# A change to a kernel

A Trainium2 kernel in raw Bass. Each change is traced through the code before it is run; then its result is given, and at the end why.

## The inputs

From the reference program:

~~~python
D_MODEL = 2048
BATCH = 1
SEQ = 512
DEPTH = 1
SB_HEADS = 16
SB_HEAD_DIM = 64
SB_WIDTH = SB_HEADS * SB_HEAD_DIM
SB_BLOCK = 128
RWKV_HEADS = 16
RWKV_HEAD_DIM = 64
RWKV_WIDTH = RWKV_HEADS * RWKV_HEAD_DIM
DECAY_LORA = 64
ICLR_LORA = 64
GATE_LORA = 160
N_SHIFT_MIX = 6
GN_EPS = 64e-5
IN_COLS = 3 * SB_WIDTH + 4 * RWKV_WIDTH + 2 * D_MODEL
IN_SPLITS = (SB_WIDTH, 2 * SB_WIDTH, 3 * SB_WIDTH,
             3 * SB_WIDTH + RWKV_WIDTH, 3 * SB_WIDTH + 2 * RWKV_WIDTH,
             3 * SB_WIDTH + 3 * RWKV_WIDTH, 3 * SB_WIDTH + 4 * RWKV_WIDTH,
             3 * SB_WIDTH + 4 * RWKV_WIDTH + D_MODEL)
PEER_HEADS = 8
PEER_TOPK = 16
N_KEYS = 128
N_EXPERTS = N_KEYS * N_KEYS
PEER_KEY_DIM = 256
PEER_CHUNK = 128
PLE_DIM = 256
LN_EPS = 1e-5
DEEPNORM_ALPHA = (2 * DEPTH) ** 0.25
DEEPNORM_BETA = (8 * DEPTH) ** -0.25
kernel_name = 'hybrid_stickbreak_rwkv7_peer_block'
~~~

The reference program's inputs, by name, type and shape:

~~~text
x: float32 [1, 512, 2048]
p: float32 [1, 1, 512, 256]
w_in: float32 [1, 2048, 11264]
rwkv_mu: float32 [1, 6, 1024]
rwkv_w0: float32 [1, 1024]
rwkv_w_lora1: float32 [1, 1024, 64]
rwkv_w_lora2: float32 [1, 64, 1024]
rwkv_a0: float32 [1, 1024]
rwkv_a_lora1: float32 [1, 1024, 64]
rwkv_a_lora2: float32 [1, 64, 1024]
rwkv_g_lora1: float32 [1, 1024, 160]
rwkv_g_lora2: float32 [1, 160, 1024]
rwkv_k_k: float32 [1, 1024]
rwkv_k_a: float32 [1, 1024]
rwkv_r_k: float32 [1, 16, 64]
rwkv_lnx_w: float32 [1, 1024]
rwkv_lnx_b: float32 [1, 1024]
w_up_a: float32 [1, 1024, 2048]
w_up_b: float32 [1, 1024, 2048]
w_o: float32 [1, 2048, 2048]
ln1_w: float32 [1, 2048]
ln1_b: float32 [1, 2048]
peer_w_q: float32 [1, 2048, 2048]
peer_sub_keys: float32 [1, 2, 128, 128]
peer_u: float32 [1, 16384, 2048]
peer_v: float32 [1, 16384, 2048]
ple_w_gate: float32 [1, 2048, 2048]
ple_w_proj: float32 [1, 256, 2048]
ln2_w: float32 [1, 2048]
ln2_b: float32 [1, 2048]
~~~

## The kernel

This version passes the check below. Parts that the changes do not touch are left out, as marked.

~~~python
import itertools
import math
from contextlib import ExitStack
import concourse.bass as bass
from concourse import mybir
P = 128
T = 512
D = 2048
KT = D // P
NB = T // P
IN_COLS = 11264
F32 = mybir.dt.float32
# ... lines 13 to 17 left out
def semaphores(nc, ctx, prefix):
    made = []
    def sem(name):
        made.append(nc.alloc_semaphore(prefix + name))
        return made[-1]
# ... lines 23 to 29 left out
        self.sem, self.first, self.names = eng_sem, first, names.split()
# ... lines 31 to 36 left out
        self.eng, self.steps, self.turn, self.n = eng, steps, turn, 0
# ... lines 38 to 44 left out
class Setup:
    def __init__(self, pool, sem):
        self.pool, self.sem, self.n = pool, sem, 0
    def step(self, ins):
        self.n += 1
        ins.then_inc(self.sem, 1)
        self.pool.wait_ge(self.sem, self.n)
    def fill(self, tile, value):
        self.step(self.pool.memset(tile, value))
    def keep(self, tile, op, pattern, channel, fill, base=0):
        self.step(self.pool.affine_select(out=tile, in_=tile, compare_op=op, fill=fill, base=base,
                                          pattern=pattern, channel_multiplier=channel))
    def identity(self, ident):
        self.fill(ident[:, :], 0.0)
        self.keep(ident[:, :], ALU.not_equal, [[-1, P]], 1, 1.0)
def split(act, dve, part, whole, hi, lo, done):
    if part == "hi":
        return act.activation(hi, whole, ACT.Copy).then_inc(done, 1)
    return dve.tensor_tensor(lo, whole, hi.bitcast(F32), ALU.subtract).then_inc(done, 1)
def product(pe, out, lhs, rhs, first, last):
    for n, (a, b) in enumerate(((0, 0), (0, 1), (1, 0))):
        mm = pe.matmul(out, lhs[a], rhs[b], start=(first and n == 0), stop=(last and n == 2))
    return mm
LATE = KT
IN_SCAN = 4
EARLY = IN_COLS // P - 2 * LATE
TURNED = EARLY + 16
# ... lines 72 to 79 left out
    b, half = TURNED + h // 2, slice(h % 2 * (D // 8), (h % 2 + 1) * (D // 8))
# ... lines 81 to 83 left out
def project_in(nc, x, w_in, proj_t, expert_u, turned_d, xt):
    GW = 256
    NQ = EARLY
    Q = 4
# ... lines 88 to 90 left out
    with ExitStack() as ctx:
        sem = semaphores(nc, ctx, "a_")
        def sb(name, shape, dt=F32):
            return ctx.enter_context(nc.sbuf_tensor("a_" + name, shape, dt))
        ident = sb("ident", [P, P])
# ... lines 96 to 98 left out
        raw = [sb(f"raw{u}", [P, KT, GW]) for u in range(2)]
        w = [[sb(f"w{s}{r}", [P, KT, P], F32R) for r in range(4)] for s in range(2)]
        ob = [sb(f"ob{u}", [P, 2, T]) for u in range(2)]
        ps = ctx.enter_context(nc.psum_tensor("a_ps", [P, 8, T], F32))
# ... lines 103 to 105 left out
        raw_in = [sem(f"raw_in{u}") for u in range(2)]
        hi_done, lo_done, blocks_done = sem("hi_done"), sem("lo_done"), sem("blocks_done")
        out_done = [sem("out_act"), sem("out_dve")]
        stored = [sem(f"stored{u}") for u in range(2)]
# ... lines 110 to 130 left out
            def store(g, u, dst):
                for o in out_done:
                    sp.wait_ge(o, g + 3)
                sp.dma_start(dst, ob[u][:, :, :]).then_inc(stored[u], 16)
# ... lines 135 to 179 left out
            def step(q, i, s, more):
                pe.wait_ge(lo_done, q + 1)
                pe.wait_ge(out_done[s % 2], i * 2 + (s // 2 + 1))
                for k in range(KT):
                    mm = product(pe, ps[:, s, :], [w[h][s][:, k, :] for h in range(2)],
                                 [xt[h][:, k, :] for h in range(2)], k == 0, k == KT - 1)
                mm.then_inc(blocks_done, 1)
            looped(pe, lambda: pe.sem_inc(blocks_done, 4), step)
        def halves(eng, part, copy, done):
# ... lines 189 to 207 left out
            def step(q, i, s, more):
                if more:
                    part_of(q + 2, i + (s + 2) // 4, (s + 2) % 4)
                if s % 2 == odd:
                    eng.wait_ge(stored[s // 2], i * 16 + 16)
                    eng.wait_ge(blocks_done, q + 5)
                    copy(ob[s // 2][:, s % 2, :], ps[:, s, :]).then_inc(out_done[odd], 1)
                if odd:
                    eng.wait_ge(u_in[s % 2], i * 128 + 64 * (s // 2 + 1))
                    eng.wait_ge(u_stored[s % 2], i * 32 + 16 * (s // 2 + 1))
                    for c in range(Q):
                        turn(eng, u_turn[s % 2][:, Q * c:Q * c + Q, :], u_raw[s % 2], c).then_inc(u_turned, 1)
# ... lines 220 to 225 left out
            halves(dve, "lo", nc.vector.tensor_copy, lo_done)
class Late:
    KQ, Q = 4, KT // 4
    def __init__(self, sb, sem, w_in, proj_t, xt, banks, first, blocks, loads, halves):
        self.xt, self.banks, self.first, self.blocks = xt, banks, first, blocks
        self.pieces, self.RR, self.WR = blocks * self.Q, loads, halves
        self.raw = [sb(f"raw{r}", [P, self.KQ, P]) for r in range(self.RR)]
        self.half = [[sb(f"half{h}{r}", [P, self.KQ, P], F32R) for r in range(self.WR)] for h in range(2)]
        self.ob = sb("ob", [P, T])
        self.raw_in = [sem(f"raw_in{r}") for r in range(self.RR)]
        self.hi, self.lo, self.used, self.kept, self.stored = (
            sem(n) for n in ("piece_hi", "piece_lo", "piece_used", "late_kept", "late_stored"))
        self.wv = w_in.rearrange("o (q k p) (n c) -> n q p (o k) c", p=P, c=P, k=self.KQ)
        self.pv = proj_t.rearrange("(b p) t -> b p t", p=P)
    def load(self, queue, i):
        if i >= self.RR:
            queue.wait_ge(self.lo, i - self.RR + 1)
        queue.dma_start(self.raw[i % self.RR][:, :, :], self.wv[self.first + i // self.Q, i % self.Q])\
             .then_inc(self.raw_in[i % self.RR], 16)
    def store(self, queue, n):
        queue.wait_ge(self.kept, n + 1)
        queue.dma_start(self.pv[self.first + n], self.ob[:, :]).then_inc(self.stored, 16)
    def finish(self, queue):
        queue.wait_ge(self.stored, 16 * self.blocks)
    def upper(self, act, i):
        act.wait_ge(self.raw_in[i % self.RR], 16 * (i // self.RR + 1))
# ... lines 252 to 271 stand in the diff
        if q == 0 and n >= 2:
            pe.wait_ge(self.kept, n - 1)
        for k in range(self.KQ):
            d = self.KQ * q + k
            mm = product(pe, self.banks[n % 2], [self.half[h][i % self.WR][:, k, :] for h in range(2)],
                         [z[:, d, :] for z in self.xt], d == 0, d == KT - 1)
        mm.then_inc(self.used, 1)
L = 64
NC = T // L
# ... lines 281 to 285 left out
PARAMS = ["rwkv_w0", "rwkv_a0", "rwkv_k_k", "rwkv_k_a", "rwkv_r_k", "rwkv_lnx_w", "rwkv_lnx_b"]
DECAY = -math.exp(-0.5)
def rwkv_prepare(nc, proj_t, rwkv_mu, vecs, w_lora1, w_lora2, a_lora1, a_lora2, g_lora1, g_lora2,
# ... lines 289 to 291 left out
    with ExitStack() as ctx:
        def sb(name, shape, dt=F32):
            return ctx.enter_context(nc.sbuf_tensor("b_" + name, shape, dt))
        sem = semaphores(nc, ctx, "b_")
        ident = sb("ident", [P, P])
# ... lines 297 to 299 left out
        rows = sb("rows", [(6 + len(PARAMS)) * MB, P])
# ... lines 301 to 323 left out
        wide = sb("wide", [P, 6, T])
# ... lines 325 to 327 left out
        vt = sb("vt", [L, NC, P])
        dec = sb("dec", [P, MB, NC])
        ps = ctx.enter_context(nc.psum_tensor("b_ps", [P, 8, T], F32))
# ... lines 331 to 334 left out
        late = Late(sb, sem, w_in, proj_t, xt, [ps[:, 6 + n, :] for n in range(2)], EARLY, LATE, 3, 4)
        u_moved = sem("u_moved")
        FIRST = 4
        AFTER = {"lora": 4, "gate": 2, "square": 2, "bonus": 2, "turned": 1}
# ... lines 339 to 465 left out
            def pieces(m, name):
                for i in pieces_of(m, name):
                    late.multiply(pe, i)
# ... lines 469 to 500 left out
        def _(act):
# ... lines 502 to 513 left out
            def pieces(m, *names):
                for name in names:
                    for i in pieces_of(m, name):
                        late.upper(act, i)
            for m in range(MB):
# ... lines 519 to 546 left out
                for g in range(2):
                    ins = act.copy(wide[:, 4 + g, :], ps[:, g, :])
                c.mark("bk_copied", ins)
                act.wait_ge(s["pe"], pe_.at(m, "v_turned"))
                for g in range(2):
                    ins = act.copy(vt[:, 4 * g:4 * g + 4, :].rearrange("p b j -> p (b j)"), ps[0:64, 2 + g, :])
                c.mark("v_copied", ins)
        @block.vector
        def _(dve):
            def par(n, m):
                return col[:, n, m:m + 1]
            def ch3(t):
                return t.rearrange("p (c l) -> p c l", l=L)
# ... lines 560 to 569 stand in the diff
                dve.wait_ge(c_in[u], 16 * (m // 2 + 1))
                c.then("diff", dve.tensor_tensor(dif[:, 0, :], zin[:, u, 0, 0:T], zin[:, u, 0, 1:], ALU.subtract))
                if m >= 2:
                    dve.wait_ge(s["pe"], p1pe.at(m - 2, "lora"))
                for j in range(3):
                    ins = dve.scalar_tensor_tensor(x3[:, u, j, :], dif[:, 0, :], par(3 + j, m), zin[:, u, 0, 1:],
# ... lines 576 to 582 stand in the diff
                dve.wait_ge(z_in[u], 48 * (m // 2 + 1))
                c.then("diff", dve.tensor_tensor(dif[:, :, :], zin[:, u, :, 0:T], zin[:, u, :, 1:], ALU.subtract))
                if m >= 1:
                    dve.wait_ge(s["pe"], pe_.at(m - 1, "v_turned"))
                for j, dst in enumerate((r, k, v)):
                    ins = dve.scalar_tensor_tensor(dst[:, :], dif[:, j, :], par(j, m), zin[:, u, j, 1:],
                                                   ALU.mult, ALU.add)
                c.then("shift", ins)
                c.mark("kk_raw", dve.tensor_scalar(kk[:, :], k[:, :], par(8, m), None, ALU.mult))
                pieces(m, "gate")
                dve.wait_ge(s["act"], ac_.at(m, "log_decay"))
                c.then("cum", dve.tensor_tensor_scan(cum[:, :], restart[:, :, :].rearrange("p c l -> p (c l)"),
                                                     lw[:, :], 0.0, ALU.mult, ALU.add))
                c.mark("cum_prev", dve.tensor_tensor(cumx[:, :], cum[:, :], lw[:, :], ALU.subtract))
                c.then("k_part", dve.tensor_scalar(k2[:, :], av[:, :], par(9, m), ka1[:, m:m + 1], ALU.mult, ALU.add))
# ... lines 598 to 617 left out
                c.mark("decay_end", dve.tensor_copy(dec[:, m, :], ch3(e_in[:, :])[:, :, L - 1]))
                dve.wait_ge(s["pe"], pe_.at(m, "bonus_sum"))
                c.mark("bonus", dve.tensor_tensor(bon[:, :], ps[:, 3, :], v[:, :], ALU.mult))
                pieces(m, "turned")
                if m >= 1:
                    dve.wait_ge(s["st_gm"], 96 * m)
                for half in range(2):
                    dve.wait_ge(s["pe"], pe_.at(m, f"chunks{half}"))
                    for e in range(2):
                        c.mark(f"masked{2 * half + e}", dve.tensor_tensor(
                            gm[:, 4 * half:4 * half + 4, e, :],
# ... lines 629 to 635 stand in the diff
        self.at = sb("at", [P, L, L])
        self.wt = sb("wt", [P, L, L])
        self.prod = sb("prod", [P, L * L // 4])
        self.a_in, self.row, self.stored = sem("a_in"), sem("row"), sem("wt_stored")
    def load(self, queue):
        queue.dma_start(self.at[:, :, :], self.gx_d).then_inc(self.a_in, 16)
    def store(self, sp):
        sp.wait_ge(self.row, 2 * L)
# ... lines 644 to 666 stand in the diff
        def sb(name, shape, dt=F32):
            return ctx.enter_context(nc.sbuf_tensor("s_" + name, shape, dt))
        sem = semaphores(nc, ctx, "s_")
        xg = [sb(f"xg{u}", [P, MB, 2, 2 * L]) for u in range(R)]
        gb = [sb(f"gb{u}", [P, 2, MB, HD]) for u in range(R)]
        vk = [sb(f"vk{u}", [P, 2, 2, MB, HD]) for u in range(R)]
        wt = [sb(f"wt{u}", [P, MB, L]) for u in range(R)]
        xs, us = sb("xs", [P, MB, HD]), sb("us", [P, MB, HD])
        ys = [sb(f"ys{u}", [P, MB, HD]) for u in range(2)]
        ident = sb("ident", [P, P])
        dec = sb("dec", [P, MB, NC])
        ps = ctx.enter_context(nc.psum_tensor("s_ps", [P, 8, T], F32))
        MH = MB // 2
        X, S = (ps[:, n:n + 2, 0:T // 2].rearrange("p h (m j) -> p h m j", j=HD) for n in (0, 4))
        U = X
        late = Late(sb, sem, w_in, proj_t, xt, [ps[:, 2 + n, :] for n in range(2)], IN_COLS // P - IN_SCAN, IN_SCAN, 3, 4)
# ... lines 683 to 686 left out
        const, dec_in, zeroed, kept = sem("const"), sem("dec_in"), sem("zeroed"), sem("kept")
# ... lines 688 to 694 left out
        def rows(e):
            return slice(64 * e, 64 * e + 64)
        def heads(half):
            return range(MH * half, MH * (half + 1))
        def part(half):
# ... lines 700 to 712 left out
            def load(c):
                u = c % R
                if c >= R:
                    sp.wait_ge(pe_.sem, pe_.at(c - R, "y"))
                sp.dma_start(xg[u][:, :, :, :], xg_d[c]).then_inc(x_in[u], 16)
                for e in range(2):
                    sp.dma_start(vk[u][rows(1 - e), e], vk_d[c, rows(1 - e)]).then_inc(x_in[u], 16)
                for e in range(2):
                    sp.dma_start(wt[u][rows(e), :, :], wv[c, e]).then_inc(rest_in[u], 16)
                sp.dma_start(gb[u][:, :, :, :], gb_d[c]).then_inc(rest_in[u], 16)
# ... lines 723 to 735 left out
        def _(pe):
# ... lines 737 to 741 left out
            for c in range(NC):
# ... lines 743 to 767 left out
                if c == 0:
                    pe.wait_ge(kept, 2 * R)
                each(range(MB), lambda m, e: pe.matmul(
                    S[rows(e), m // MH, m % MH, :], vk[u][:, e, 1, m, :], vk[u][:, e, 0, m, :], start=m % MH == 0, stop=False,
                    skip_group_check=True))
                for half in range(2):
# ... lines 774 to 777 left out
                    each(heads(half), lambda m, e: pe.matmul(
                        S[rows(e), m // MH, m % MH, :], gb[u][rows(e), 1, m, :], us[rows(e), m, :], start=False, stop=True,
                        skip_group_check=True)).then_inc(pe_.sem, 1)
                each(range(MB), lambda m, e: pe.matmul(
                    Y[rows(e), m, :], gb[u][rows(e), 0, m, :], us[rows(e), m, :], start=False, stop=True,
                    skip_group_check=True)).then_inc(pe_.sem, 1)
                late.multiply(pe, 2 * c + 1)
        @block.scalar
        def _(act):
            for i in range(AHEAD):
                late.upper(act, i)
            for c in range(NC):
# ... lines 790 to 794 left out
                for i in range(2 * c + AHEAD, min(2 * c + AHEAD + 2, late.pieces)):
                    late.upper(act, i)
# ... lines 797 to 799 left out
                t.mark("y", act.copy(ys[c % 2][:, :, :], Y[:, :, :]))
        @block.vector
        def _(dve):
            for e in range(2):
                dve.memset(vk[0][rows(e), e, 0, :, :], 0.0).then_inc(zeroed, 1)
            dve.wait_ge(const, 2)
            for u in range(R):
                for e in range(2):
                    dve.tensor_copy(vk[u][rows(e), e, 1, :, :],
# ... lines 809 to 815 stand in the diff
                t.mark("x0", dve.tensor_copy(xs[:, part(0), :], X[:, 0, :, :]))
                dve.wait_ge(pe_.sem, pe_.at(c, "u0"))
                t.mark("u0", dve.tensor_copy(us[:, part(0), :], U[:, 0, :, :]))
                after = vk[(c + 1) % R]
                for half in range(2):
                    dve.wait_ge(pe_.sem, pe_.at(c, f"s{half}"))
                    for e in range(2):
                        t.mark(f"state{half}{e}", dve.tensor_tensor(
# ... lines 824 to 833 stand in the diff
    at0 = [sum(width[:j]) for j in range(NB)]
# ... lines 835 to 879 stand in the diff
                for n in range(3):
                    sp.dma_start(qkv[p % 2][:, n, :], pv[n * MB + p]).then_inc(qkv_in[p % 2], 16)
            def store(p):
                for e in range(2):
                    sp.wait_ge(copied[e], p + 1)
                sp.dma_start(at_d[p], oc[p % 2][:, :]).then_inc(out_stored[p % 2], 16)
            load(0)
            for i in range(RR):
                late.load(sp, i)
            load(1)
            for i in range(RR, PIECES):
                late.load(sp, i)
# ... lines 892 to 908 stand in the diff
                sp.wait_ge(out_stored[b], 16 * (NPAIR // 2))
            late.finish(sp)
            sp.wait_ge(u_moved, 64 * 2 * (MOVED - MOVED_BESIDE_RWKV))
# ... lines 912 to 1067 stand in the diff
GATE_A, GATE_B = 7 * MB, 7 * MB + KT
def finish_and_mix(nc, y_d, cols_d, bonus_d, gate_d, proj_t, at_d, yb2, w_up_a, w_up_b, w_o, ctx_mixed, ctx_next):
    GB, GW, G = 2, 256, D // 256
    AHEAD, SLOTS, OPEN_B, BANKS, TURN_AT = 5, 8, 3, 6, 6
# ... lines 1072 to 1075 left out
    MERGED = units.index((1, 0))
    with ExitStack() as ctx_rows:
        y, sq, gate, bonus = (ctx_rows.enter_context(nc.sbuf_tensor("m_" + n, [P, MB, T], F32))
                              for n in ("y", "sq", "gate", "bonus"))
    mixed = [ctx_mixed.enter_context(nc.sbuf_tensor(f"mixed_{p}", [P, KT, T], F32R)) for p in ("hi", "lo")]
    at2 = [ctx_next.enter_context(nc.sbuf_tensor(f"m_at{p}", [P, MB, T], F32R)) for p in range(2)]
    next_w = [[z[:, MB // 2 * u:MB // 2 * (u + 1), :] for u in range(2)] for z in at2]
    raw_ring = [ctx_next.enter_context(nc.sbuf_tensor(f"m_raw{q}", [P, MB * GW], F32)) for q in range(3)]
    raw = [z[:, :].rearrange("p (k c) -> p k c", c=GW) for z in raw_ring]
# ... lines 1085 to 1087 left out
    with ExitStack() as ctx:
        def sb(name, shape, dt=F32):
            return ctx.enter_context(nc.sbuf_tensor("m_" + name, shape, dt))
        sem = semaphores(nc, ctx, "m_")
        ident = sb("ident", [P, P])
# ... lines 1093 to 1098 left out
        ps = ctx.enter_context(nc.psum_tensor("m_ps", [P, 8, T], F32))
        const, col_in, bonus_in, gate_in = sem("const"), sem("col_in"), sem("bonus_in"), sem("gate_in")
        y_in = [sem(f"y_in{n}") for n in range(NB)]
        centre_ = Steps(sem("centred"), 0, "sum mean centre")
# ... lines 1103 to 1105 left out
        turned, scaled, out, yb_hi, yb_lo = sem("turned"), sem("scaled"), sem("out"), sem("yb_hi"), sem("yb_lo")
# ... lines 1107 to 1109 left out
        raw_in = [sem(f"raw_in{q}") for q in range(3)]
        ga_in, gb_in = [sem(f"ga_in{u}") for u in range(SLOTS)], [sem(f"gb_in{u}") for u in range(OPEN_B)]
        next_hi, next_lo = sem("next_hi"), sem("next_lo")
        made, ga_open, gb_open, ga_gated, gb_gated, summed, mixed_hi, mixed_lo = (
            sem(n) for n in ("made", "ga_open", "gb_open", "ga_gated", "gb_gated", "summed", "mixed_hi", "mixed_lo"))
# ... lines 1115 to 1303 left out
                c.then("sum", dve.tensor_reduce(mean[:, n, :], heads(y, n), AX, ALU.add))
# ... lines 1305 to 1390 left out
    def __init__(self, nc, ctx, prefix, sem, early=False):
# ... lines 1392 to 1420 left out
    def vector(self, dve, n, x, gain, shift):
        self.moments(dve, n, x)
        self.inverse(dve, n)
        self.scale(dve, n, x, gain, shift)
# ... lines 1425 to 1441 left out
def out_project(nc, mixed, w, raw, w_o, x, ln_w, ln_b, x1_d, expert_u, turned_d, query_raw, query_in, w_q):
    GW, G = 512, D // 512
    KQ = 4
    PIECES = G * (KT // KQ)
    with ExitStack() as ctx:
        def sb(name, shape, dt=F32):
            return ctx.enter_context(nc.sbuf_tensor("o_" + name, shape, dt))
        sem = semaphores(nc, ctx, "o_")
        ident = sb("ident", [P, P])
# ... lines 1451 to 1455 left out
        ps = ctx.enter_context(nc.psum_tensor("o_ps", [P, 8, T], F32))
        const, x_in, ln_in, w_hi, w_lo = sem("const"), sem("x_in"), sem("ln_in"), sem("w_hi"), sem("w_lo")
        raw_in = [sem(f"raw_in{u}") for u in range(3)]
        made, added, turned, stored = sem("made"), sem("added"), sem("turned"), sem("stored")
# ... lines 1460 to 1543 left out
            def keep(n):
                for k in range(0, KT, 4):
                    act.wait_ge(turned, (n * KT + k) // 4 + 1)
                    split(nc.scalar, nc.vector, "hi", *turned_of(n, k), x2_hi)
# ... lines 1548 to 1558 left out
            def add(g):
                for n in range(NB):
                    j = NB * g + n
                    c = slice(GW * g, GW * (g + 1))
                    dve.wait_ge(made, NB * ((g + 1) * KQ - 1) + n + 1)
                    dve.scalar_tensor_tensor(res[:, n, c], res[:, n, c], ALPHA, ps[:, j % 8, :],
                                             ALU.mult, ALU.add).then_inc(added, 1)
                if g < G - 1:
                    dve.wait_ge(added, NB * (g + 1))
                    for n in range(NB):
                        norm.stats_of(dve, n, g, res[:, n, :])
# ... lines 1570 to 1618 left out
        def sb(name, shape, dt=F32):
            return ctx.enter_context(nc.sbuf_tensor("f_" + name, shape, dt))
        sem = semaphores(nc, ctx, "f_")
        ident = sb("ident", [P, P])
        keys = sb("keys", [P, 2, P])
        keys_t = sb("keys_t", [P, 2, NKEY])
        raw = [sb(f"raw{u}", [P, KT, GW]) for u in range(2)]
# ... lines 1626 to 1628 left out
        rest = sb("rest", [P, NB, NKEY])
# ... lines 1630 to 1635 left out
        half = sb("half", [P, 2, NB, TOPK], U32)
# ... lines 1637 to 1645 left out
        ps = ctx.enter_context(nc.psum_tensor("f_ps", [P, 8, T], F32))
        const, keys_in, keys_turned, keys_kept = sem("const"), sem("keys_in"), sem("keys_turned"), sem("keys_kept")
        w_hi, w_lo = sem("w_hi"), sem("w_lo")
        raw_in = [sem(f"raw_in{u}") for u in range(2)]
# ... lines 1650 to 1786 left out
            def scores(j):
                pe.wait_ge(q_kept, j + 1)
                if j == 0:
                    pe.wait_ge(keys_kept, 1)
                    pe.wait_ge(pt_lo, KP)
                if j >= 4:
                    pe.wait_ge(s_kept, j - 3)
                for n in range(NB):
                    mm = pe.matmul(ps[:, 4 + j % 4, n * P:(n + 1) * P], q[j % 2][:, n * P:(n + 1) * P],
                                   keys_t[:, j % 2, :], start=True, stop=True)
                mm.then_inc(s_made, 1)
# ... lines 1798 to 1943 left out
                c.mark("index", dve.scalar_tensor_tensor(fetch_idx[0][:, here], found[0][:, 0, here], float(NKEY),
                                                         found[1][:, 0, here], ALU.mult, ALU.add))
# ... lines 1946 to 1951 left out
            c.then("first", dve.tensor_copy(sums, b3[:, :, 0]))
            c.mark("less", dve.tensor_tensor(b3, b3, sums.unsqueeze(2).broadcast_to(over), ALU.subtract))
            dve.wait_ge(exped, 1)
            c.then("sum", dve.tensor_reduce(sums, b3, AX, ALU.add))
# ... lines 1956 to 1979 left out
        def sb(name, shape, dt=F32):
            return ctx.enter_context(nc.sbuf_tensor("g_" + name, shape, dt))
        sem = semaphores(nc, ctx, "g_")
        ident = sb("ident", [P, P])
# ... lines 1984 to 1991 left out
        ps = ctx.enter_context(nc.psum_tensor("g_ps", [P, 8, T], F32))
        const, named, turned, kept = sem("const"), sem("named"), sem("turned"), sem("kept")
        ones_made, made, grid_kept = sem("ones_made"), sem("made"), sem("grid_kept")
# ... lines 1995 to 2091 left out
    GRP, Q = 4, 4
# ... lines 2093 to 2096 left out
    AR, RR, UR, VR, WR = 7, 4, 3, 2, 3
# ... lines 2098 to 2100 left out
        def sb(name, shape, dt=F32, side="left"):
            return ctx.enter_context(nc.sbuf_tensor("h_" + name, shape, dt, side=side))
        sem = semaphores(nc, ctx, "h_")
# ... lines 2104 to 2110 left out
        rows = [sb(f"rows{r}", [P, D], side="right") for r in range(RR)]
        x1 = [sb(f"x1_{n}", [P, D], side="right") for n in ("first", "few")]
        acts = sb("acts", [P, JOBS])
        ps = ctx.enter_context(nc.psum_tensor("h_ps", [P, 8, T], F32))
# ... lines 2115 to 2313 left out
            def add(y):
                bank, n = bank_of(y)
                c = y % CH
                if c >= ADDED:
                    return
                dve.wait_ge(y_made, y + 1)
                out, made = yt[:, c, :], ps[:, bank, 0:DENSE]
                if y < CH:
                    dve.tensor_copy(out, made).then_inc(y_added, 1)
                else:
                    dve.tensor_tensor(out, out, made, ALU.add).then_inc(y_added, 1)
# ... lines 2325 to 2389 left out
        def sb(name, shape, dt=F32):
            return ctx.enter_context(nc.sbuf_tensor("r_" + name, shape, dt))
        sem = semaphores(nc, ctx, "r_")
        ident = sb("ident", [P, P])
        fold = sb("fold", [P, FEW])
        base = [sb(f"base{n}", [P, D]) for n in range(NB)]
        gain, shift = sb("gain", [P, D]), sb("shift", [P, D])
        norm = Norm(nc, ctx, "r", sem)
        ps = ctx.enter_context(nc.psum_tensor("r_ps", [P, 8, T], F32))
        const, ln_in, turned, summed, stored = (sem(n) for n in ("const", "ln_in", "turned", "summed", "stored"))
# ... lines 2400 to 2486 left out
    xt = [ctx_x.enter_context(nc.sbuf_tensor(f"xt_{p}", [P, KT, T], F32R)) for p in ("hi", "lo")]
# ... lines 2488 to 2542 left out
~~~

## The check

Each version is built for the chip and then run in the instruction-level simulator with its race detector on. The run must end, and the outputs must be finite and agree with the reference within bounds. A version can fail by a data race, a semaphore race, a deadlock, NaN or inf, wrong values, a read of memory that it has not written, or a refusal by the build. The simulator fills memory that was never written with NaN and refuses most reads of bytes that still belong to an earlier tile.

## Change 1, to the kernel above

~~~diff
--- before.py
+++ after.py
@@ -252,20 +252,24 @@
         if i >= self.WR:
             act.wait_ge(self.used, i - self.WR + 1)
         act.activation(self.half[0][i % self.WR][:, :, :], self.raw[i % self.RR][:, :, :], ACT.Copy).then_inc(self.hi, 1)
-    def lower(self, dve, i):
-        dve.wait_ge(self.raw_in[i % self.RR], 16 * (i // self.RR + 1))
+    def lower(self, eng, i):
+        eng.wait_ge(self.raw_in[i % self.RR], 16 * (i // self.RR + 1))
         if i >= self.WR:
-            dve.wait_ge(self.used, i - self.WR + 1)
-        dve.wait_ge(self.hi, i + 1)
-        dve.tensor_tensor(self.half[1][i % self.WR][:, :, :], self.raw[i % self.RR][:, :, :],
+            eng.wait_ge(self.used, i - self.WR + 1)
+        eng.wait_ge(self.hi, i + 1)
+        eng.tensor_tensor(self.half[1][i % self.WR][:, :, :], self.raw[i % self.RR][:, :, :],
                           self.half[0][i % self.WR][:, :, :].bitcast(F32), ALU.subtract).then_inc(self.lo, 1)
-        if i % self.Q == self.WR - 1 and i >= self.Q:
-            self.keep(dve, i // self.Q - 1)
-    def keep(self, dve, n):
-        dve.wait_ge(self.used, self.Q * n + self.Q)
+    def keeps_at(self, i):
+        return i // self.Q - 1 if i % self.Q == self.WR - 1 and i >= self.Q else None
+    def lower_and_keep(self, dve, i):
+        self.lower(dve, i)
+        if self.keeps_at(i) is not None:
+            self.keep(dve, dve.tensor_copy, self.keeps_at(i))
+    def keep(self, eng, copy, n):
+        eng.wait_ge(self.used, self.Q * n + self.Q)
         if n >= 1:
-            dve.wait_ge(self.stored, 16 * n)
-        dve.tensor_copy(self.ob[:, :], self.banks[n % 2]).then_inc(self.kept, 1)
+            eng.wait_ge(self.stored, 16 * n)
+        copy(self.ob[:, :], self.banks[n % 2]).then_inc(self.kept, 1)
     def multiply(self, pe, i):
         n, q = divmod(i, self.Q)
         pe.wait_ge(self.lo, i + 1)
@@ -560,10 +564,10 @@
             dve.wait_ge(s["act"], AC0)
             dve.tensor_scalar(ka1[:, :], col[:, 9, :], -1.0, 1.0, ALU.mult, ALU.add).then_inc(s["dve"], 1)
             for i in range(FIRST):
-                late.lower(dve, i)
+                late.lower_and_keep(dve, i)
             def pieces(m, name):
                 for i in pieces_of(m, name):
-                    late.lower(dve, i)
+                    late.lower_and_keep(dve, i)
             for m in range(MB):
                 c = Turn(dve, p1dve, m)
                 u = m % 2
@@ -576,7 +580,7 @@
                                                    ALU.mult, ALU.add)
                 c.then("shift", ins)
             for i in range(FIRST, FIRST + AFTER["lora"]):
-                late.lower(dve, i)
+                late.lower_and_keep(dve, i)
             for m in range(MB):
                 c = Turn(dve, dv_, m)
                 u = m % 2
@@ -629,7 +633,7 @@
                             ps[:, 4 + e, :].rearrange("p (a j) -> p a j", j=2 * L),
                             mask[:, :, :].rearrange("p a l -> p (a l)").unsqueeze(1).broadcast_to([P, 4, 2 * L]),
                             ALU.mult))
-            late.keep(dve, LATE - 1)
+            late.keep(dve, dve.tensor_copy, LATE - 1)
 class Inverse:
     def __init__(self, sb, sem, gx_d, wt_d):
         self.gx_d, self.wt_d = gx_d, wt_d
@@ -644,23 +648,22 @@
         sp.dma_start(self.wt_d, self.wt[:, :, :]).then_inc(self.stored, 16)
     def finish(self, sp):
         sp.wait_ge(self.stored, 16)
-    def vector(self, dve, between):
-        at, wt, row = self.at, self.wt, self.row
+    def begin(self, dve):
+        wt, row = self.wt, self.row
         dve.memset(wt[:, :, :], 0.0).then_inc(row, 1)
         dve.wait_ge(row, 1)
         dve.memset(wt[:, :, :].rearrange("p j t -> p (j t)")[:, 0:L * L:L + 1], 1.0).then_inc(row, 1)
-        dve.wait_ge(row, 2)
         dve.wait_ge(self.a_in, 16)
-        for s in range(L - 1):
-            later = L - 1 - s
-            wide = [P, s + 1, later]
-            tile = self.prod[:, 0:(s + 1) * later].rearrange("p (j t) -> p j t", t=later)
-            dve.tensor_tensor(tile, wt[:, 0:s + 1, s].unsqueeze(2).broadcast_to(wide),
-                              at[:, s, s + 1:L].unsqueeze(1).broadcast_to(wide), ALU.mult).then_inc(row, 1)
-            dve.wait_ge(row, 2 * s + 3)
-            dve.tensor_tensor(wt[:, 0:s + 1, s + 1:L], wt[:, 0:s + 1, s + 1:L], tile, ALU.add).then_inc(row, 1)
-            between(s + 1)
-            dve.wait_ge(row, 2 * s + 4)
+    def step(self, dve, s):
+        at, wt, row = self.at, self.wt, self.row
+        later = L - 1 - s
+        wide = [P, s + 1, later]
+        tile = self.prod[:, 0:(s + 1) * later].rearrange("p (j t) -> p j t", t=later)
+        dve.wait_ge(row, 2 * s + 2)
+        dve.tensor_tensor(tile, wt[:, 0:s + 1, s].unsqueeze(2).broadcast_to(wide),
+                          at[:, s, s + 1:L].unsqueeze(1).broadcast_to(wide), ALU.mult).then_inc(row, 1)
+        dve.wait_ge(row, 2 * s + 3)
+        dve.tensor_tensor(wt[:, 0:s + 1, s + 1:L], wt[:, 0:s + 1, s + 1:L], tile, ALU.add).then_inc(row, 1)
 def rwkv_scan(nc, xg_d, gb_d, vk_d, decay_d, wt_d, y_d, proj_t, w_in, xt):
     R = 4
     with ExitStack() as ctx:
@@ -809,7 +812,7 @@
                                     ident[rows(e), rows(e)].unsqueeze(1).broadcast_to([64, MB, HD])).then_inc(kept, 1)
             dve.wait_ge(dec_in, 16)
             for i in range(AHEAD):
-                late.lower(dve, i)
+                late.lower_and_keep(dve, i)
             for c in range(NC):
                 t = Turn(dve, dv_, c)
                 dve.wait_ge(pe_.sem, pe_.at(c, "x0"))
@@ -824,10 +827,11 @@
                             after[rows(e), e, 0, part(half), :], S[rows(e), half, :, :],
                             dec[rows(e), part(half), c:c + 1].broadcast_to([64, MH, HD]), ALU.mult))
                 for i in range(2 * c + AHEAD, min(2 * c + AHEAD + 2, late.pieces)):
-                    late.lower(dve, i)
-            late.keep(dve, IN_SCAN - 1)
+                    late.lower_and_keep(dve, i)
+            late.keep(dve, dve.tensor_copy, IN_SCAN - 1)
 NPAIR = MB
 EXP_LN_SET = 6
+MASKED = -1.0e30
 def attention_and_inverse(nc, proj_t, at_d, gx_d, wt_d, w_in, xt, expert_u, raw_d):
     pv = proj_t.rearrange("(b p) t -> b p t", p=P)
     width = [T - P * j for j in range(NB)]
@@ -835,45 +839,53 @@
     TOTAL = sum(width)
     BLOCKS = LATE - IN_SCAN
     PIECES = BLOCKS * Late.Q
-    AFTER = {"sums0": 1, "sums1": 1, "scores0": 2, "scores1": 2}
+    AFTER = {"scores": 3, "sums0": 1, "sums1": 1, "values": 1}
     PER_PAIR = sum(AFTER.values())
     assert PER_PAIR * NPAIR == PIECES
     with ExitStack() as ctx:
         def sb(name, shape, dt=F32):
             return ctx.enter_context(nc.sbuf_tensor("d_" + name, shape, dt))
         sem = semaphores(nc, ctx, "d_")
-        ident = sb("ident", [P, P])
-        tri = sb("tri", [P, P])
-        neg = sb("neg", [P, P])
+        made = sb("made", [P, 4, P])
+        const = sb("const", [P, 4, P], F32R)
+        ident = made[:, 0, :]
+        keep_all, neg, tri, masked = (const[:, n, :] for n in range(4))
         qkv = [sb(f"qkv{b}", [P, 3, T]) for b in range(2)]
         qs = [sb(f"qs{b}", [P, T]) for b in range(2)]
         vt = [sb(f"vt{b}", [P, NB, P]) for b in range(2)]
         na = [sb(f"na{e}", [P, TOTAL]) for e in range(2)]
-        sp_ = [sb(f"sp{e}", [P, NB, T]) for e in range(2)]
-        w = [sb(f"w{e}", [P, NB, T]) for e in range(2)]
+        re = [sb(f"re{e}", [P, TOTAL]) for e in range(2)]
+        sp_ = [[sb(f"sp{h}{e}", [P, TOTAL], F32R) for e in range(2)] for h in range(2)]
+        w = [sb(f"w{e}", [P, TOTAL]) for e in range(2)]
         oc = [sb(f"oc{b}", [P, T]) for b in range(2)]
         ps = ctx.enter_context(nc.psum_tensor("d_ps", [P, 8, T], F32))
-        re = [sb(f"re{e}", [P, TOTAL]) for e in range(2)]
         late = Late(sb, sem, w_in, proj_t, xt, [ps[:, 6 + n, :] for n in range(2)], IN_COLS // P - LATE, BLOCKS, 2, 3)
         RR, WR, Q = late.RR, late.WR, late.Q
         inverse = Inverse(sb, sem, gx_d, wt_d)
-        const, scaled = sem("const"), sem("scaled")
+        filled, rounded, scaled = sem("filled"), sem("rounded"), sem("scaled")
         v_turned, v_copied = [sem(f"v_turned{e}") for e in range(2)], [sem(f"v_copied{e}") for e in range(2)]
         qkv_in = [sem(f"qkv_in{b}") for b in range(2)]
         out_stored = [sem(f"out_stored{b}") for b in range(2)]
-        (z_done, abs_done, exp_done, ln_done, sp_done, sp_masked, sum_done, w_done, w_masked, out_done, copied) = (
+        (z_done, abs_done, exp_done, ln_done, sp_done, sp_hi, sp_lo, sum_done, w_done, out_done, copied) = (
             [sem(f"{n}{e}") for e in range(2)] for n in (
-                "z_done", "abs_done", "exp_done", "ln_done", "sp_done", "sp_masked", "sum_done", "w_done",
-                "w_masked", "out_done", "copied"))
+                "z_done", "abs_done", "exp_done", "ln_done", "sp_done", "sp_hi", "sp_lo", "sum_done", "w_done",
+                "out_done", "copied"))
         u_moved = sem("u_moved")
         block = ctx.enter_context(nc.Block())
         def z_of(e, j):
             return ps[:, 3 * e + min(j, 2), (2 * P if j == 3 else 0):(2 * P if j == 3 else 0) + width[j]]
+        def z_parts(e):
+            return ps[:, 3 * e, :], ps[:, 3 * e + 1:3 * e + 3, 0:3 * P]
+        def parts(tile):
+            return tile[:, 0:T], tile[:, T:TOTAL].rearrange("p (b t) -> p b t", t=3 * P)
         def spare(e, j):
             return ps[:, 3 * e + 1 + j, 3 * P:4 * P]
-        cost = [0] + [t * (L - t) + 200 for t in range(1, L)]
-        BESIDE = PIECES * 5 // 6
-        due = [WR + (BESIDE - WR) * sum(cost[:t + 1]) // sum(cost) for t in range(L)]
+        cost = [(t + 1) * (L - 1 - t) + 130 for t in range(L - 1)]
+        ROOM = {"before": 2000, "between": 1500, "pair": 16500}
+        rooms = [ROOM["before"]] + [ROOM["between"], ROOM["pair"]] * NPAIR
+        given = [sum(rooms[:n + 1]) / sum(rooms) * sum(cost) for n in range(len(rooms))]
+        upto = [0] + [sum(sum(cost[:t + 1]) <= g + 1 for t in range(L - 1)) for g in given]
+        upto[-1] = L - 1
         @block.sync
         def _(sp):
             def load(p):
@@ -892,17 +904,16 @@
                 if i - RR < 2 * (MOVED - MOVED_BESIDE_RWKV):
                     move_u(sp, expert_u, raw_d, 2 * MOVED_BESIDE_RWKV + i - RR, u_moved)
                 p, n = divmod(i - RR, PER_PAIR)
-                if n == 0 and p + 2 < NPAIR and p >= 0:
+                if n == 0 and p + 2 < NPAIR:
                     sp.wait_ge(z_done[1], p + 1)
                     load(p + 2)
                 if n == 4 and 1 <= p < NPAIR - 1:
                     store(p - 1)
                 if i % Q == 0 and i >= 2 * Q:
                     late.store(sp, i // Q - 2)
-                if i == BESIDE + RR + 1:
-                    inverse.store(sp)
             late.store(sp, BLOCKS - 2)
             store(NPAIR - 2)
+            inverse.store(sp)
             late.store(sp, BLOCKS - 1)
             store(NPAIR - 1)
             for b in range(2):
@@ -912,156 +923,178 @@
             inverse.finish(sp)
         @block.gpsimd
         def _(pool):
-            c = Setup(pool, const)
+            inverse.load(pool)
+            c = Setup(pool, filled)
             c.identity(ident)
-            c.fill(neg[:, :], -1.0)
-            c.fill(tri[:, :], -1.0)
-            c.keep(tri[:, :], ALU.is_ge, [[-1, P]], 1, 0.0)
-            assert c.n == 5
-            inverse.load(pool)
-            def causal(tile, done):
-                pool.affine_select(out=tile[:, :, 0:P], in_=tile[:, :, 0:P], compare_op=ALU.is_gt, fill=0.0,
-                                   base=0, pattern=[[0, NB], [1, P]], channel_multiplier=-1).then_inc(done, 1)
-            def first(p, e):
-                if p >= 1:
-                    pool.wait_ge(sum_done[e], p)
-                pool.wait_ge(ln_done[e], p + 1)
-                for j in range(NB):
-                    a = slice(at0[j], at0[j] + width[j])
-                    ins = pool.tensor_tensor(sp_[e][:, j, 0:width[j]], re[e][:, a], na[e][:, a], ALU.add)
-                ins.then_inc(sp_done[e], 1)
-                pool.wait_ge(sp_done[e], p + 1)
-                causal(sp_[e], sp_masked[e])
-            def second(p, e):
-                pool.wait_ge(w_done[e], p + 1)
-                causal(w[e], w_masked[e])
-            for e in range(2):
-                first(0, e)
-            for p in range(NPAIR):
-                for e in range(2):
-                    second(p, e)
-                if p + 1 < NPAIR:
-                    for e in range(2):
-                        first(p + 1, e)
+            c.fill(made[:, 1:3, :], -1.0)
+            c.keep(made[:, 2, :], ALU.is_ge, [[-1, P]], 1, 0.0)
+            c.fill(made[:, 3, :], 0.0)
+            c.keep(made[:, 3, :], ALU.is_gt, [[1, P]], -1, MASKED)
+            assert c.n == 6
+            for i in range(PIECES):
+                late.lower(pool, i)
         @block.tensor
         def _(pe):
-            def scores(p, e):
+            def scores(p):
                 b = p % 2
                 pe.wait_ge(qkv_in[b], 48 * (p // 2 + 1))
+                for e in range(2):
+                    if p >= 1:
+                        pe.wait_ge(v_copied[e], p)
+                    for j in range(2):
+                        t = pe.transpose(spare(e, j), qkv[b][:, 2, (2 * e + j) * P:(2 * e + j + 1) * P], ident)
+                    t.then_inc(v_turned[e], 1)
                 pe.wait_ge(scaled, p + 1)
-                if p >= 1:
-                    pe.wait_ge(v_copied[e], p)
-                    pe.wait_ge(copied[e], p)
-                for j in range(2):
-                    t = pe.transpose(spare(e, j), qkv[b][:, 2, (2 * e + j) * P:(2 * e + j + 1) * P], ident[:, :])
-                t.then_inc(v_turned[e], 1)
-                r = slice(64 * e, 64 * e + 64)
+                for e in range(2):
+                    if p >= 1:
+                        pe.wait_ge(copied[e], p)
                 for j in range(NB):
-                    mm = pe.matmul(z_of(e, j), qkv[b][r, 1, j * P:(j + 1) * P], qs[b][r, j * P:T],
-                                   start=(j < 3), stop=False, skip_group_check=True)
-                mm.then_inc(z_done[e], 1)
+                    for e in range(2):
+                        r = slice(64 * e, 64 * e + 64)
+                        pe.matmul(z_of(e, j), qkv[b][r, 1, j * P:(j + 1) * P], qs[b][r, j * P:T],
+                                  start=(j < 3), stop=False, skip_group_check=True)
+                if p == 0:
+                    pe.wait_ge(rounded, 1)
+                for e in range(2):
+                    for j in range(NB):
+                        mm = pe.matmul(z_of(e, j)[:, 0:P], keep_all, masked, start=False, stop=False,
+                                       skip_group_check=True)
+                    mm.then_inc(z_done[e], 1)
             def sums(p, e):
-                pe.wait_ge(sp_masked[e], p + 1)
+                pe.wait_ge(sp_lo[e], p + 1)
                 for j in range(NB):
                     for i in range(j, NB):
-                        mm = pe.matmul(z_of(e, j)[:, (i - j) * P:width[j]], (tri if i == j else neg)[:, :],
-                                       sp_[e][:, i, 0:width[i]], start=False, stop=(i == NB - 1),
-                                       skip_group_check=True)
+                        for h in range(2):
+                            mm = pe.matmul(z_of(e, j)[:, (i - j) * P:width[j]], tri if i == j else neg,
+                                           sp_[h][e][:, at0[i]:at0[i] + width[i]], start=False,
+                                           stop=(i == NB - 1 and h == 1), skip_group_check=True)
                 mm.then_inc(sum_done[e], 1)
-            def values(p, e):
-                for z in range(2):
-                    pe.wait_ge(v_copied[z], p + 1)
-                pe.wait_ge(w_masked[e], p + 1)
+            def values(p):
+                for e in range(2):
+                    pe.wait_ge(v_copied[e], p + 1)
+                for e in range(2):
+                    pe.wait_ge(w_done[e], p + 1)
                 for j in range(NB):
-                    mm = pe.matmul(ps[:, 3 * e, j * P:T], vt[p % 2][:, j, :], w[e][:, j, 0:width[j]],
-                                   start=(j == 0), stop=(j == NB - 1), skip_group_check=True)
-                mm.then_inc(out_done[e], 1)
-            def pieces(first, count):
-                for i in range(first, first + count):
+                    for e in range(2):
+                        r = slice(64 * e, 64 * e + 64)
+                        mm = pe.matmul(ps[r, 3 * e, j * P:T], vt[p % 2][:, j, r], w[e][:, at0[j]:at0[j] + width[j]],
+                                       start=(j == 0), stop=(j == NB - 1), skip_group_check=True)
+                        if j == NB - 1:
+                            mm.then_inc(out_done[e], 1)
+            def pieces(p, name):
+                names = list(AFTER)
+                first = p * PER_PAIR + sum(AFTER[n] for n in names[:names.index(name)])
+                for i in range(first, first + AFTER[name]):
                     late.multiply(pe, i)
-            pe.wait_ge(const, 5)
-            scores(0, 0)
-            scores(0, 1)
+            pe.wait_ge(filled, 2)
+            scores(0)
             for p in range(NPAIR):
-                i = p * PER_PAIR
+                pieces(p, "scores")
                 for e in range(2):
                     sums(p, e)
-                    pieces(i, AFTER[f"sums{e}"])
-                    i += AFTER[f"sums{e}"]
-                for e in range(2):
-                    values(p, e)
-                    if p + 1 < NPAIR:
-                        scores(p + 1, e)
-                    pieces(i, AFTER[f"scores{e}"])
-                    i += AFTER[f"scores{e}"]
+                    pieces(p, f"sums{e}")
+                values(p)
+                pieces(p, "values")
+                if p + 1 < NPAIR:
+                    scores(p + 1)
         @block.scalar
         def _(act):
             def scale(p):
                 act.wait_ge(qkv_in[p % 2], 48 * (p // 2 + 1))
                 act.activation(qs[p % 2][:, :], qkv[p % 2][:, 0, :], ACT.Copy, scale=HD ** -0.5).then_inc(scaled, 1)
-            def first(p, e):
-                act.wait_ge(v_turned[e], p + 1)
+            def magnitudes(p, e):
                 act.wait_ge(z_done[e], p + 1)
-                for j in range(2):
-                    ins = act.copy(vt[p % 2][:, 2 * e + j, :], spare(e, j))
-                ins.then_inc(v_copied[e], 1)
                 if p >= 1:
-                    act.wait_ge(sp_done[e], p)
-                for j in range(NB):
-                    a = slice(at0[j], at0[j] + width[j])
-                    act.activation(re[e][:, a], z_of(e, j), ACT.Relu)
-                    ins = act.activation(na[e][:, a], z_of(e, j), ACT.Abs)
+                    act.wait_ge(sp_lo[e], p)
+                for z, up in zip(z_parts(e), parts(re[e])):
+                    act.activation(up, z, ACT.Relu)
+                for z, size in zip(z_parts(e), parts(na[e])):
+                    ins = act.activation(size, z, ACT.Abs)
                 ins.then_inc(abs_done[e], 1)
+            def logs(p, e):
                 act.wait_ge(abs_done[e], p + 1)
                 act.activation(na[e][:, :], na[e][:, :], ACT.Exp, scale=-1.0).then_inc(exp_done[e], 1)
                 act.wait_ge(exp_done[e], p + 1)
                 act.activation(na[e][:, :], na[e][:, :], ACT.Ln, bias=1.0).then_inc(ln_done[e], 1)
-            def second(p, e):
+            def round_sums(p, e):
+                act.wait_ge(sp_done[e], p + 1)
+                if p >= 1:
+                    act.wait_ge(sum_done[e], p)
+                split(act, nc.vector, "hi", re[e][:, :], sp_[0][e][:, :], sp_[1][e][:, :], sp_hi[e])
+            def keep_values(p, e):
+                act.wait_ge(v_turned[e], p + 1)
+                for j in range(2):
+                    ins = act.copy(vt[p % 2][:, 2 * e + j, :], spare(e, j))
+                ins.then_inc(v_copied[e], 1)
+            def weights(p, e):
                 if p >= 1:
                     act.wait_ge(out_done[e], p)
                 act.wait_ge(sum_done[e], p + 1)
-                for j in range(NB):
-                    ins = act.activation(w[e][:, j, 0:width[j]], z_of(e, j), ACT.Exp)
+                for z, part in zip(z_parts(e), parts(w[e])):
+                    ins = act.activation(part, z, ACT.Exp)
                 ins.then_inc(w_done[e], 1)
-            def third(p, e):
+            def keep_out(p, e):
                 if p >= 2:
                     act.wait_ge(out_stored[p % 2], 16 * (p // 2))
                 act.wait_ge(out_done[e], p + 1)
                 r = slice(64 * e, 64 * e + 64)
                 act.copy(oc[p % 2][r, :], ps[r, 3 * e, :]).then_inc(copied[e], 1)
-            def upper(first, end):
-                for i in range(first, min(end, PIECES)):
+            def upper(i):
+                if i < PIECES:
+                    if late.keeps_at(i) is not None:
+                        late.keep(act, act.copy, late.keeps_at(i))
                     late.upper(act, i)
             act.add_instruction(mybir.InstLoadActFuncSet(
                 act_func_set_id=EXP_LN_SET, name=nc.get_next_instruction_name(),
                 engine=mybir.EngineType.Activation, ins=[], outs=[]))
             scale(0)
-            first(0, 0)
-            first(0, 1)
-            done = 0
+            act.wait_ge(filled, 6)
+            act.activation(const[:, :, :], made[:, :, :], ACT.Copy).then_inc(rounded, 1)
+            for i in range(WR):
+                upper(i)
             for p in range(NPAIR):
+                ahead = p * PER_PAIR + WR
+                magnitudes(p, 0)
+                logs(p, 0)
+                upper(ahead)
+                magnitudes(p, 1)
+                round_sums(p, 0)
+                logs(p, 1)
+                upper(ahead + 1)
+                round_sums(p, 1)
                 if p + 1 < NPAIR:
                     scale(p + 1)
-                given = p * PER_PAIR + WR
                 for e in range(2):
-                    upper(done, given)
-                    done, given = given, given + AFTER[f"sums{e}"]
-                    second(p, e)
+                    keep_values(p, e)
+                upper(ahead + 2)
+                weights(p, 0)
+                upper(ahead + 3)
+                weights(p, 1)
+                upper(ahead + 4)
                 for e in range(2):
-                    upper(done, given)
-                    done, given = given, given + AFTER[f"scores{e}"]
-                    third(p, e)
-                    if p + 1 < NPAIR:
-                        first(p + 1, e)
+                    keep_out(p, e)
+                upper(ahead + 5)
+            late.keep(act, act.copy, BLOCKS - 1)
         @block.vector
         def _(dve):
-            def pieces(first, end):
-                for i in range(first, end):
-                    late.lower(dve, i)
-            pieces(0, WR)
-            inverse.vector(dve, lambda t: pieces(due[t - 1], due[t]))
-            pieces(due[L - 1], PIECES)
-            late.keep(dve, BLOCKS - 1)
+            def rows(n):
+                for s in range(upto[n], upto[n + 1]):
+                    inverse.step(dve, s)
+            def add(p, e):
+                dve.wait_ge(ln_done[e], p + 1)
+                dve.tensor_tensor(re[e][:, :], re[e][:, :], na[e][:, :], ALU.add).then_inc(sp_done[e], 1)
+            def rest(p, e):
+                dve.wait_ge(sp_hi[e], p + 1)
+                split(nc.scalar, dve, "lo", re[e][:, :], sp_[0][e][:, :], sp_[1][e][:, :], sp_lo[e])
+            inverse.begin(dve)
+            rows(0)
+            for p in range(NPAIR):
+                add(p, 0)
+                rows(2 * p + 1)
+                rest(p, 0)
+                add(p, 1)
+                rest(p, 1)
+                rows(2 * p + 2)
 GN_EPS = 64e-5
 LN_EPS = 1e-5
 ALPHA = 2 ** 0.25
~~~

### Trace

1. Hunks in order.
- `Late.lower`, `keep`: engine becomes a parameter; `keeps_at`, `lower_and_keep` added; callers in `rwkv_prepare` and `rwkv_scan` renamed.
- `Inverse.vector` splits into `begin` and `step`; semaphore `row`.
- `MASKED`, new `AFTER`; tiles `made`, `const` (F32R), `sp_` hi and lo, flat `w`; semaphores `filled`, `rounded`, `sp_hi`, `sp_lo`; `z_parts`, `parts`, `upto`.
- Sync: `p >= 0` dropped, `inverse.store` moved.
- Pool: builds `made`, runs `late.lower`; `causal`, `first`, `second` go.
- PE: `scores(p)` and `values(p)` cover both heads; mask matmul; `sums` on hi and lo; banks 0 to 5.
- ACT: split into small functions, takes `late.keep` (banks 6, 7).
- DVE: `add`, `rest`, `rows`.

2. Numbers. `BLOCKS` = 16 − 4 = 12, `Q` = 4, `PIECES` = 48, `PER_PAIR` = 6, so `NPAIR` = 8. `RR` = 2, `WR` = 3. `width` = 512, 384, 256, 128; `at0` = 0, 512, 896, 1152; `TOTAL` = 1280.

3. Renamed callers. `keeps_at` repeats the old test and `dve.tensor_copy` is the old copy; the instructions are unchanged. In the sync loop `i` starts at `RR`, so `p >= 0` always held.

4. `Inverse`. `begin` leaves `row` at 2. `step(0)` waits 2, raises 3, waits 3, raises 4; `step(62)` waits 126 and ends at 128 = `2 * L`, the value `store` awaits. `rooms` has 17 entries, `upto` 18; `rows(16)` ends at `upto[17]` = 63. All 63 steps run once.

5. PSUM layout. For e = 0: `z_of` gives bank 0 whole, bank 1 [0:384], bank 2 [0:256], bank 2 [256:384]. `z_parts` reads bank 0 and banks 1, 2 at [0:384]; `parts` maps them to 0:512, 512:896, 896:1280, which agrees with `at0`. `spare` is [384:512] of banks 1, 2. j = 3 has `start=False`; j = 2 cleared bank 2's bits just before, so it overwrites. The transposes precede those matmuls, and clearing bits keeps their data. The mask matmul adds onto columns [0:128] of each block, all just written.

6. Interleaved heads on PE. e = 0 and e = 1 use different row tiles in `scores`, but banks 0 to 2 against 3 to 5: no shared bank. In `values`, out is `ps[0:64, 0]` and `ps[64:128, 3]`, which `keep_out` reads as `ps[r, 3 * e, :]`.

7. Mask values. `identity` fills 1.0 where `not_equal` fails, so `affine_select` keeps where the test holds. `masked` keeps 0 where column − partition > 0 and is −1e30 elsewhere, the region `causal` zeroed. There Relu gives 0, Abs 1e30, Exp(−1e30) 0, Ln(0 + 1) 0, so `re` is 0. The final Exp of about −1e30 gives 0. No inf arises. All four planes of `made` are written (`filled` 2, 3, 4, 5, 6) before `act.wait_ge(filled, 6)`; PE's transposes need only `filled` 2; `rounded` guards the first read of `const`.

8. Is a bank shared by PE and ACT unordered? `keep_values(p, e)` reads `spare` in banks 1, 2 (or 4, 5) waiting only on `v_turned`. `sums(p, 0)` writes banks 0 to 2 after `pe.wait_ge(sp_lo[e], p + 1)`. Chain for p = 0: ACT `round_sums(0, 0)` raises `sp_hi[0]`, DVE `rest(0, 0)` raises `sp_lo[0]` = 1, PE starts `sums(0, 0)` once pieces 0 to 2 are issued. ACT then runs `logs(0, 1)`, `upper(4)`, `round_sums(0, 1)`, `scale(1)`, `keep_values(0, 0)`. `upper(4)` waits `used` ≥ 2, pieces 0 and 1, which precede `sums(0, 0)`. `round_sums(0, 1)` waits `sp_done[1]`, from DVE only. `keep_values` waits `v_turned[0]` ≥ 1, long met. None of these is `sum_done[0]`, and `sums` has no wait on `v_copied`; that wait stands in `values`. So ACT's read of `ps[:, 1, 384:512]` and PE's writes to `ps[:, 1, 0:384]` are unordered, all 128 partitions, same bank.

9. Did the old code order them? `first(p, e)` copied `spare` after `act.wait_ge(z_done[e], p + 1)` and before Relu, Abs, Exp and Ln, whose `ln_done` led to `sp_masked` and so to `sums`. Moving the copy after `round_sums` removes that order. The Trainium skill, "PSUM — Partial Sum Buffer", states that a TensorE write and a ScalarE read on one bank and quadrant collide even at disjoint columns, raising an error. For e = 1 the overlap is tight: `rest(0, 1)` follows `round_sums(0, 1)` closely, so `sums(0, 1)` on banks 3 to 5 may run as `keep_values(0, 1)` reads banks 4, 5. Timing may separate them, since `sums(0, 1)` sits behind `sums(0, 0)` and piece 3, which needs `upper(3)` only. The missing order holds for every pair: a bank conflict.

10. Other SBUF orders. `magnitudes` overwrites `re`, `na` after `sp_lo[e]` ≥ p, which follows `add` and `rest` of p − 1. `round_sums` writes hi after `sum_done[e]` ≥ p; `rest` writes lo after `sp_hi`, which inherits that. `weights` waits `out_done[e]` ≥ p. `vt[p % 2]` is rewritten after `v_turned` of pair p, raised by transposes later on PE than `values(p − 2)`, and after ACT's own `out_done` waits. `scale(p + 1)` writes `qs` after `magnitudes(p, 1)` waited `z_done[1]` ≥ p + 1. `scores(p + 1)` rewrites z after `copied[e]`, which ACT raises after `weights`. These close.

11. Deadlock? ACT `upper(i)` needs `used` ≥ i − 2. p = 0: `upper(3)` needs piece 0, `upper(4)` piece 1, `upper(5)` piece 2, all before `sums(0, 0)`. `upper(6)` needs piece 3, after `sums(0, 0)`, and keeps block 0 at `used` ≥ 4, the same value. `upper(7)` needs piece 4, `upper(8)` piece 5 after `values(0)`, whose `w_done` came earlier. Keeps fall at i = 6, 10, …, 46 (blocks 0 to 10), then block 11. Keep at i = 10 needs `stored` ≥ 16, issued on sync at i = 8 after `lo` ≥ 7: reachable. `store(p − 1)` at i = 12 needs `copied` ≥ 1, raised before `upper(8)`. `load(2)` at i = 2 waits `z_done[1]` ≥ 1, with `scores(0)` first on PE. No cycle shows; the waits of `late.load` for `raw` use `lo`, which Pool raises after `hi`.

12. Pool legality and space. `late.lower(pool, i)` touches only SBUF (`raw`, `half`). Its output is F32R; whether Pool may write that type, the Trainium skill does not say. Space: `sp_` 16 to 20 KiB, `w` 16 to 10 KiB, constants 1.5 to 4 KiB: growth 0.5 KiB.

13. Weighing. A refusal of Pool's F32R write would come first but rests on nothing printed. The unordered bank access of steps 8 and 9 follows from printed lines and exists from pair 0. Forecast: the race detector should report a PSUM bank conflict between `keep_values` and `sums`; a pass remains possible if only overlapping bytes are compared.

Verdict before the run: it fails with a data race (chance of passing: 22 in 100).

### Result

The version failed with a data race.

~~~text
PsumBankConflict: PSUM bank conflict (core 0): Activation READ(d_ps) and the earlier PE WRITE(d_ps) both use PSUM bank 1, partitions 0-31, and nothing orders them: the earlier instruction is PE instruction #3927 and engine Activation is only synchronized with PE instructions through #3901.
Prior Instruction I-4680 :  PE Matmult out=[dt.float32@d_ps_set+768:[[4096, 128], [1, 128]]] in=[dt.float32r@d_sp10_set+1152:[[1280, 128], [1, 128]], dt.float32r@d_const_set+128:[[512, 128], [1, 128]]] start_tensor_calc=False stop_tensor_calc=True tile_size=(128, 128) tile_position=(0, 0) 
Current Instruction I-5919 : ACT TensorCopy wait:S[d_v_turned0]>=1 out=[dt.float32@d_vt0_set:[[512, 128], [1, 128]]] in=[dt.float32@d_ps_set+896:[[4096, 128], [1, 128]]] 
~~~

## Trying a fix

Step 8 found it: Activation's read is `keep_values(p, 0)` copying `spare(0, 0)`, offset 896; PE's #3927 is `sums`, writing bank 1 at 768. `v_turned0` orders nothing after the transposes. `sums` must await `v_copied[e]`; the wait in `values` comes too late.

~~~diff
--- before.py
+++ after.py
@@ -962,4 +962,5 @@
                     mm.then_inc(z_done[e], 1)
             def sums(p, e):
+                pe.wait_ge(v_copied[e], p + 1)
                 pe.wait_ge(sp_lo[e], p + 1)
                 for j in range(NB):
~~~

Each `sums(p, e)` now follows the copies of its own banks. The new risk is a deadlock: before `keep_values(p, 0)`, ACT passes `upper(ahead + 1)`, piece 6p + 4, which needs `used` of 6p + 2, and PE has issued pieces 6p to 6p + 2 by then. `round_sums(p, 1)` needs only DVE and the previous pair's sums. No cycle shows. A different fault in the parts after this point, or in the values, remains possible. Chance of passing: 83 in 100.

The patched version passed the check.

The run confirms the cause and the patch, which cures the fault; it shows no deadlock and no later fault. The patched version was not run on a chip. Given up is an overlap: the j = 0 matmuls of `sums(p, e)`, in banks 0 and 3, which hold no `spare` columns, now wait for the copies too, and `sums(p, 0)` waits behind `round_sums(p, 1)`. The `v_copied` waits in `values` are redundant now.

## Why change 1 failed

The rule is from the Trainium skill, "PSUM — Partial Sum Buffer": a TensorE write and a ScalarE read in one bank and quadrant at the same time collide, even at disjoint columns. A chip on which the two overlap would raise the collision error and could read wrong `vt` values. Before the change, the place of the copies in `first(p, e)`, ahead of the activations that led to `sums`, protected them.

The trace in hindsight. Step 8 decided it: it followed ACT's waits, found none on `sum_done[0]`, and named the bank and the disjoint columns. Step 9 named the order that was lost.

Step 12 left Pool's F32R write open: the build accepted it, since the run reached the simulator. Step 13's doubt about a comparison of bytes only is settled: the detector reports disjoint columns of one bank on the same partitions. Step 9's conflict for e = 1, on banks 4 and 5, is unreported; the patched version orders it too.

To carry over. When a PSUM access moves in its engine's queue, list every access by another engine to the same bank and 32-partition quadrant, at any columns, and find the semaphore waits that order each against the moved one. An order that came only from the old position is lost with the move.
